# A change to a kernel

A Trainium2 kernel in raw Bass. Each change is traced through the code before it is run; then its result is given, and at the end why.

## The inputs

From the reference program:

~~~python
D_MODEL = 1024
BATCH = 1
SEQ = 1024
DEPTH = 2
DEC_BATCH = 8
DEC_SEQ = 8
PAST_LEN = 2048
PAGE_SIZE = 128
N_EVEN = (DEPTH + 1) // 2
N_ODD = DEPTH // 2
HEAD_DIM = 64
NSA_HEADS = 8
NSA_KV_HEADS = 2
NSA_GROUP = NSA_HEADS // NSA_KV_HEADS
CMP_BLOCK = 64
SEL_BLOCK = CMP_BLOCK
CMP_HIDDEN = 64
SEL_TOPK = 16
NSA_WINDOW = 512
SEL_FORCE = 1.0e4
SSM_HEADS = 8
SSM_HEAD_DIM = 64
SSM_D_INNER = SSM_HEADS * SSM_HEAD_DIM
SSM_GROUPS = 2
SSM_STATE = 128
SSM_CONV = 4
SSM_CHUNK = 128
SSM_CONV_DIM = SSM_D_INNER + 2 * SSM_GROUPS * SSM_STATE
SWA_HEADS = 16
SWA_KV_HEADS = 2
SWA_GROUP = SWA_HEADS // SWA_KV_HEADS
SWA_WINDOW = 128
FFN_HIDDEN = -(-8 * D_MODEL // (3 * 256)) * 256
Q_BLK = 128
RMS_EPS = 1e-6
NSA_WIDTH = NSA_HEADS * HEAD_DIM
NSA_KV_WIDTH = 2 * NSA_KV_HEADS * HEAD_DIM
EVEN_SPLITS = (NSA_WIDTH, NSA_KV_WIDTH, NSA_KV_WIDTH, NSA_KV_WIDTH, 3 * NSA_HEADS, SSM_D_INNER, SSM_CONV_DIM, SSM_HEADS)
EVEN_PROJ = sum(EVEN_SPLITS)
F32 = jnp.float32
~~~

The reference program's inputs, by name, type and shape:

~~~text
x_prompt: float32 [1, 1024, 1024]
x_sample: float32 [8, 8, 1024]
cache_nsa_cmp_kv: float32 [1, 160, 128, 2, 2, 64]
cache_nsa_slc_kv: float32 [1, 160, 128, 2, 2, 64]
state_nsa_win_kv: float32 [1, 8, 512, 2, 2, 64]
state_ssm: float32 [1, 8, 8, 64, 128]
state_ssm_conv: float32 [1, 8, 3, 1024]
state_swa_kv: float32 [1, 8, 128, 2, 2, 64]
page_table: int32 [8, 16]
norm_mix: float32 [2, 1024]
norm_ffn: float32 [2, 1024]
norm_final: float32 [1024]
w_in_even: float32 [1, 1024, 2848]
w_out_even: float32 [1, 1024, 1024]
cmp_pe_k: float32 [1, 64, 64]
cmp_w1_k: float32 [1, 64, 64, 64]
cmp_w2_k: float32 [1, 64, 64]
cmp_pe_v: float32 [1, 64, 64]
cmp_w1_v: float32 [1, 64, 64, 64]
cmp_w2_v: float32 [1, 64, 64]
ssm_conv_w: float32 [1, 4, 1024]
ssm_conv_b: float32 [1, 1024]
ssm_dt_bias: float32 [1, 8]
ssm_a_log: float32 [1, 8]
ssm_d: float32 [1, 8]
ssm_norm: float32 [1, 512]
w_in_odd: float32 [1, 1024, 1280]
w_out_odd: float32 [1, 1024, 1024]
swa_sinks: float32 [1, 16]
w_gate_up: float32 [2, 1024, 5632]
w_down: float32 [2, 2816, 1024]
~~~

## The kernel

This version passes the check below. Parts that the changes do not touch are left out, as marked.

~~~python
from contextlib import ExitStack
import numpy as np
import concourse.bass as bass
from concourse import mybir
F32 = mybir.dt.float32
F32R = mybir.dt.float32r
I32 = mybir.dt.int32
ALU = mybir.AluOpType
ACT = mybir.ActivationFunctionType
AX_X = mybir.AxisListType.X
P = 128
HALF = 64
D_MODEL = 1024
KC = D_MODEL // P
SEQ = 1024
NB = 8
DL = 8
TS = NB * DL
T = SEQ + TS
PT = SEQ // P
NT = PT + 1
# ... lines 22 to 30 left out
NCB = PAST // BLK
PCB = SEQ // BLK
# ... lines 33 to 40 left out
FFN = 2816
FC = FFN // P
FG = 4
# ... lines 44 to 48 left out
WCOL = 256
# ... lines 50 to 66 left out
def constants():
# ... lines 68 to 83 left out
    hh = p // PCB
# ... lines 85 to 137 left out
        self.engine, self.sem, self.n = engine, sem, 0
# ... lines 139 to 142 left out
def build(nc, d, const):
    ctx = ExitStack()
    with ctx:
# ... lines 146 to 148 left out
        def sem(name):
            if name not in sems:
                sems[name] = ctx.enter_context(nc.semaphore(name))
            return sems[name]
        x0, h0, kv0, q0, z0, b0, w0 = 0, 8704, 17408, 24536, 28888, 33240, 42160
        c0, d0, e0 = h0 + KC * T, h0 + 2 * KC * T, h0 + 3 * KC * T
# ... lines 155 to 162 left out
        h_hi, h_lo, r_d = spots[0:KC], spots[KC:2 * KC], spots[2 * KC:]
# ... lines 164 to 168 left out
        def at(start, *shape, parts=P):
            size = int(np.prod(shape))
            v = arena[0:parts, start:start + size]
            if len(shape) == 2:
                v = v.rearrange("p (a b) -> p a b", a=shape[0])
            if len(shape) == 3:
                v = v.rearrange("p (a b c) -> p a b c", a=shape[0], b=shape[1])
            if len(shape) == 4:
                v = v.rearrange("p (a b c e) -> p a b c e", a=shape[0], b=shape[1], c=shape[2])
            return v
        xT = at(x0, KC, T)
# ... lines 180 to 189 left out
        spot_b, spot_d = ([at(o + k * T, T, 1)[:, :, 0] for k in range(KC)] for o in (h0, d0))
        a_hi, a_lo, a_raw = r_d[:FG], r_d[FG:], spot_d[FG:]
        acc_sq = at(acc0, T, 1)[:, :, 0]
# ... lines 193 to 197 left out
        ones = sb("ones", [P, P])
        cols = sb("cols", [P, 84])
        row40 = sb("row40", [1, 40])
        eps_c = sb("eps_c", [P, 1])
        blocks = sb("blocks", [P, NB * NCB + NB * P])
# ... lines 203 to 205 left out
        rtok = sb("rtok", [P, NT])
# ... lines 207 to 218 left out
        ps = ctx.enter_context(nc.psum_tensor("ps", [P, 8, 512], F32))
# ... lines 220 to 224 left out
        unit_free = [sem("unit_free0"), sem("unit_free1")]
# ... lines 226 to 305 left out
        class Engine:
# ... lines 307 to 316 left out
            def after(self, name, n=1):
                v = self.count.get(name, 0)
                self.count[name] = v + n
                return v
# ... lines 321 to 327 left out
            def unit_start(self, s):
                if self.seen[s]:
                    self.e.wait_ge(unit_free[s], self.seen[s])
# ... lines 331 to 333 left out
            def unit_wait(self, s):
                self.seen[s] += 1
                self.e.wait_ge(unit_ready[s], self.seen[s])
        def gain(kind, l=0):
            return {"mix": KC * l, "ffn": 2 * KC + KC * l, "final": 4 * KC, "ssm": 5 * KC}[kind]
        CONV_W, CONV_B = 44, 76
# ... lines 340 to 401 left out
        def load(e, name, after=None):
            if after:
                e.wait_ge(stage_end, END[after])
            for dst, src in loads[name]:
                e.dma_start(dst, src).then_inc(sem(name), 16)
# ... lines 407 to 409 left out
        def store(e, dst, src):
            stores[0] += 1
            e.dma_start(dst, src).then_inc(stored, 16)
        def rows(x):
            return x.rearrange("t a g e -> t (a g e)")
        def tile_n(i):
            return P if i < PT else TS
        def toks(i):
            return slice(i * P, i * P + tile_n(i))
        rs_flat = rstd[:].rearrange("p a b -> p (a b)")[:, 0:T]
        PIECES = [("kv", m, i) for m in range(3) for i in range(NT)]
        for kind, units in (("x", XC), ("q", R0), ("z", R0)):
# ... lines 422 to 438 left out
        def step_wait(e, engine, name):
            e.wait_ge(sem(f"front_{engine}"), FRONT_STEPS[engine].index(name) + 1)
# ... lines 441 to 470 left out
        class Evict:
            def __init__(self, e, act):
                self.e, self.act, self.n = e, act, 0
            def __call__(self, count=1):
                for _ in range(count):
# ... lines 476 to 486 left out
                    if kind == "kv":
                        n = tile_n(i)
                        dst = kvt[0:n, i, (u - 1) * 256:u * 256] if u else xg[0][:, 1 + i] if i < PT else cmp_new
                        if u == 0:
                            copy(gd[0:n, i], src[0:n, WCOL:WCOL + 32])
                        copy(dst, src[0:n, 0:WCOL]).then_inc(done, 1)
# ... lines 493 to 501 left out
        def front_pe(pe, E):
            loaded(pe, "ident_in")
            piece = Pieces(pe, E)
            for step in range(NT + 2):
# ... lines 506 to 514 left out
                if step == 0:
                    loaded(pe, "setup_in")
                    step_wait(pe, "dve", "ones")
# ... lines 518 to 599 left out
        def front_dve(dve, E):
            v, ch = nc.vector, E.chain
            v.memset(eps_c[:], EPS)
            v.memset(ones[:], 1.0).then_inc(sem("front_dve"), 1)
# ... lines 604 to 616 left out
            dve.sem_inc(sem("front_dve"), 1)
            evict = Evict(dve, False)
            for step in range(NT + 2):
                if step < NT:
                    i, n = step, tile_n(step)
                    dve.wait_ge(sem("rtok"), i + 1)
# ... lines 623 to 721 left out
        def front_act(act, E):
            load(act, "table_in")
            load(act, "setup_in")
            step_wait(act, "dve", "ones")
            evict = Evict(act, True)
            for step in range(NT + 2):
                if step < NT:
# ... lines 729 to 731 left out
                    nc.scalar.activation(rtok[0:n, i:i + 1], rtok[0:n, i:i + 1], ACT.Sqrt, scale=1.0 / D_MODEL, bias=eps_c[0:n])\
                        .then_inc(sem("rtok"), 1)
# ... lines 734 to 742 left out
            step_wait(act, "dve", "cols")
            nc.scalar.activation(a_exp, a_exp, ACT.Exp)
            step_wait(act, "dve", "abs_dt")
            nc.scalar.activation(soft[1], soft[1], ACT.Exp, scale=-1.0).then_inc(sem("front_act"), 1)
# ... lines 747 to 752 left out
            for c in range(XC):
                evict(3)
                piece_evicted(act, FIRST["x"] + 3 * c + 2)
                for out, taps in conv_parts(c):
                    i = nc.scalar.activation(out, taps[0], ACT.Identity, scale=cols[:, CONV_W + c:CONV_W + c + 1],
                                             bias=cols[:, CONV_B + c:CONV_B + c + 1])
# ... lines 759 to 768 left out
        def hidden_act(act, batch):
            act.wait_ge(sem("w1_used"), (batch + 1) * W1_CHUNKS)
            step_wait(act, "dve", "pe_hid")
            for kv in range(2):
                i = nc.scalar.activation(hid[batch][:, kv], ps[:, kv, 0:2 * ROWS[batch]], ACT.Gelu_apprx_tanh,
                                         bias=pe_hid[:, kv:kv + 1])
# ... lines 775 to 831 left out
        def front_sp(sp, weights):
            load(sp, "ident_in")
            for i in range(NT):
                src = d["x_prompt"][0, i * P:(i + 1) * P] if i < PT else d["x_sample"].rearrange("b t n -> (b t) n")
                sp.dma_start(xin[i][0:tile_n(i)], src).then_inc(sem(f"x_in{(i + 1) // 2}"), 16)
# ... lines 837 to 1095 left out
        def ssm_pool(pool, E):
# ... lines 1097 to 1100 left out
            step_wait(pool, "dve", "final")
# ... lines 1102 to 1154 left out
        def window_load(e, b):
            src = d["state_nsa_win_kv"][0, b].rearrange("(j p) a g e -> p j a (g e)", p=P)
            for h, dst in enumerate((win_k[b], win_v[b])):
                e.dma_start(dst, src[:, :, h]).then_inc(sem(f"win_in{SEQ_SLOT[b]}"), 16)
        def attn_pe(pe, E):
            step_wait(pe, "dve", "final")
# ... lines 1161 to 1249 left out
        def attn_dve(dve, E):
            v, ch = nc.vector, E.chain
            dve.wait_ge(sem("kt_tr"), 1)
            v.tensor_copy(kS[:], ps[:, 0:3].rearrange("p b c -> p (b c)")[:, 0:T])
# ... lines 1254 to 1261 left out
            def score(u, g):
                _, i, br = UNITS[u]
                n = key_tiles(u)[1] * P
                bias = (bias_s, bias_w)[br]
# ... lines 1266 to 1270 left out
                v.tensor_tensor_reduce(sp3[u % 3][:, g, 0:n], scores(u, g), bias[:, g, bias.shape[2] - n:], -1.0, -NEG,
                                       ALU.add, ALU.min, negm[:, m:m + 1]).then_inc(sem("at_scored"), 1)
            def finish(ri):
# ... lines 1274 to 1277 left out
                ch(v.reciprocal(s, got[:, :, HD]))
# ... lines 1279 to 1285 left out
            def new_rows():
# ... lines 1287 to 1290 left out
                for g in range(G):
                    half = slice(g * HD, (g + 1) * HD)
# ... lines 1293 to 1295 left out
            for step in range(n_units + 4):
# ... lines 1297 to 1309 left out
                if step in Z_STEPS:
                    j = Z_STEPS.index(step)
# ... lines 1312 to 1314 left out
                    if j >= 2:
                        dve.wait_ge(sem("z_sq"), j)
                        v.tensor_tensor(z_sum, z_sum, xc[:, j - 1], ALU.add).then_inc(sem("z_summed"), 1)
        Z_STEPS = (8, 12, 16, 20, 24)
        z_sum = xc[:, 0]
        def attn_act(act, E):
            act.wait_ge(sem("kt_tr"), 2)
            nc.scalar.copy(kW, ps[:, 3:6].rearrange("p b c -> p (b c)")[:, 0:T]).then_inc(sem("kt_w"), 1)
            n_units = len(UNITS)
            def expo(u, g):
# ... lines 1325 to 1327 left out
                nc.scalar.activation(sp3[u % 3][:, g, 0:n], sp3[u % 3][:, g, 0:n], ACT.Exp, scale=-1.0,
                                     bias=negm[:, m:m + 1]).then_inc(sem("at_exp"), 1)
            def out(ri):
                r, i, _ = UNITS[2 * ri]
                act.wait_ge(sem("at_ot"), ri + 1)
                nc.scalar.copy(oN[:, r, toks(i)], ps[:, 6 + ri % 2, 384:512]).then_inc(sem("at_oT"), 1)
            for step in range(1, n_units + 5):
# ... lines 1335 to 1341 left out
                if step - 2 in Z_STEPS[:R0]:
                    j = Z_STEPS.index(step - 2)
                    act.wait_ge(sem("z_gated"), j + 1)
                    nc.scalar.activation(xc[:, j], zT[:, j], ACT.Square).then_inc(sem("z_sq"), 1)
# ... lines 1346 to 1352 left out
        def halves(places, keys, vals, pages):
            at_k, at_v = ([places[slot] + half * P for slot, half in which] for which in (keys, vals))
# ... lines 1355 to 1392 left out
        def turned(e, b):
            e.wait_ge(sem("dt_tr"), dgroups.index(("k", b, 4)) + 1)
# ... lines 1395 to 1425 left out
        def dec_pe(pe, E):
            loaded(pe, "dec_in")
            pe.wait_ge(sem("q_rows"), 1)
            for b in range(NB):
                part = slice(b % 2 * HD, (b % 2 + 1) * HD)
# ... lines 1431 to 1455 left out
            def score(b, j):
                part = slice(b % 2 * HD, (b % 2 + 1) * HD)
                group_copied(pe, dgroups.index(("k", b, j)))
# ... lines 1459 to 1464 left out
            def values(bp):
# ... lines 1466 to 1484 left out
                pair = [(b, slice(b % 2 * HD, (b % 2 + 1) * HD)) for b in (2 * bp, 2 * bp + 1)]
                selected, window, compressed = (slice(k * P, (k + 1) * P) for k in (1, 2, 3))
# ... lines 1487 to 1499 left out
            def turn_out(bp):
                pe.wait_ge(sem("dt_ob"), bp + 1)
                bank = group("o", bp, 0)
                nc.tensor.transpose(bank[:, 0:P], ob_dec[bp % 2], ident[:]).then_inc(sem("dt_tr"), 1)
            for j in range(5):
                turn_keys(0, j)
            for b in range(NB):
# ... lines 1507 to 1530 left out
                if b in (4, 6):
                    turn_out(b // 2 - 2)
                if b % 2 and b > 1:
                    values(b // 2 - 1)
            turn_out(2)
            values(3)
            turn_out(3)
        def copy_keys(act, b):
            for j in range(5):
                k = dgroups.index(("k", b, j))
# ... lines 1541 to 1545 left out
        def copy_probs(e, copy, which, bp):
            for j in range(6):
                if copied_by("p", j) != which:
                    continue
                k = dgroups.index(("p", bp, j))
# ... lines 1551 to 1559 left out
                i.then_inc(sem(f"dt_cp_{which}"), 1)
        def dec_act(act, E):
# ... lines 1562 to 1567 left out
            E.chain(nc.scalar.activation(rs_flat, rs_flat, ACT.Ln, scale=1.0 / SX, bias=eps_c[:]))
            nc.scalar.activation(rs_flat, rs_flat, ACT.Exp, scale=-0.5).then_inc(sem("dt_ce"), 1)
            for bp in range(NB // 2):
# ... lines 1571 to 1575 left out
                nc.scalar.activation(ds, ds, ACT.Exp, scale=-1.0, bias=small[:, 0:1], accum_out=small[:, 2:3])
                act.wait_ge(sem("dt_m"), 2 * bp + 2)
                nc.scalar.activation(dw, dw, ACT.Exp, bias=small[:, 1:2], accum_out=small[:, 3:4])\
# ... lines 1579 to 1585 left out
        def copy_out(act, bp):
            k = dgroups.index(("o", bp, 0))
            act.wait_ge(sem("dt_tr"), k + 1)
            for b in (2 * bp, 2 * bp + 1):
                for g in range(G):
                    half = slice(g * HD, (g + 1) * HD)
# ... lines 1592 to 1596 left out
        def dec_dve(dve, E):
            v, ch = nc.vector, E.chain
            dve.wait_ge(sem("z_total"), 1)
            for k, (a, b) in enumerate(SPLIT):
# ... lines 1601 to 1606 left out
            ch(v.tensor_tensor(pc, ps[:, 0, 0:P].rearrange("p (b n) -> p b n", b=4),
                               dec_cmp.unsqueeze(1).to_broadcast([P, 4, NCB]), ALU.add))
# ... lines 1609 to 1613 left out
            v.tensor_reduce(grow, gp.rearrange("p b (h k) -> p b k h", k=3), AX_X, ALU.add)
            dve.wait_ge(sem("dt_ce"), 1)
            ch(v.tensor_reduce(d4, pc, AX_X, ALU.add))
            ch(v.reciprocal(d4, d4))
# ... lines 1618 to 1629 left out
            ch(v.tensor_tensor(ra, ra, rb, ALU.add))
            ch(v.tensor_reduce(imp, ra, AX_X, ALU.add))
# ... lines 1632 to 1634 left out
            def finish(bp):
# ... lines 1636 to 1638 left out
                ch(v.scalar_tensor_tensor(out=o, in0=ps[:, 5, 2 * P:3 * P], scalar=small[:, 5:6], in1=o, op0=ALU.mult, op1=ALU.add))
                v.tensor_tensor(o, o, ps[:, 5, 3 * P:], ALU.add).then_inc(sem("dt_ob"), 1)
            for bp in range(NB // 2):
# ... lines 1642 to 1644 left out
                else:
                    dve.wait_ge(sem("dt_tr"), dgroups.index(("p", bp - 1, 5)) + 1)
                v.tensor_tensor(ds[:, NCB], ps[:, 5, 0:TS], dec_new[:, bp], ALU.add)
                i = v.tensor_tensor(dw[:, WIN0:], ps[:, 5, TS:2 * TS], dec_new[:, bp], ALU.add)
                if bp == 0:
                    ch(i)
                    i = v.tensor_scalar(selb[:, :, 0:NCB], ps[:, 5, 384:512].rearrange("p (b n) -> p b n", b=4), -NEG, NEG,
                                        ALU.mult, ALU.add)
                i.then_inc(sem("dt_read"), 1)
                v.tensor_tensor(ds[:, 0:NCB], ps[:, 0:4].rearrange("p a (b c) -> p (a b) c", c=BLK),
                                dec_off.unsqueeze(1).to_broadcast([P, NCB, BLK]), ALU.add)
                v.tensor_tensor(dw[:, 0:WIN0], ps[:, 4], dec_win, ALU.add).then_inc(sem("dt_read"), 1)
                dve.wait_ge(sem("dt_read"), 2 * bp + 2)
                if bp == 0:
                    ch(v.tensor_tensor(selb[:, :, 0:NCB], selb[:, :, 0:NCB], dec_blk.unsqueeze(1).to_broadcast([P, 4, NCB]),
                                       ALU.add))
                v.tensor_tensor_reduce(ds, ds, selb[:, bp].unsqueeze(2).to_broadcast([P, NCB + 1, BLK]), -1.0, -NEG,
                                       ALU.add, ALU.min, small[:, 0:1]).then_inc(sem("dt_m"), 1)
# ... lines 1663 to 1666 left out
                v.scalar_tensor_tensor(out=zT[:, bp], in0=zT[:, bp], in1=rs_flat, scalar=cols[:, gain("ssm") + bp:gain("ssm") + bp + 1],
# ... lines 1668 to 1671 left out
                ch(v.reciprocal(small[:, 4:6], small[:, 2:4]))
# ... lines 1673 to 1675 left out
        N_FFN = sum(e - f + D_MODEL // down_cols(f, e) for f, e in FGROUPS)
        YB = (4, 0, 2)
# ... lines 1678 to 1685 left out
        def split_panel(pe, E, cols):
            n = E.dense
            E.dense += 1
            pe.wait_ge(w_split, n + 1)
            return [x[n % WSLOTS].rearrange("p (k n) -> p k n", n=cols) for x in (w_hi, w_lo)]
        def panel_used(E, s):
            dense_done.append((unit_ready[s], E.seen[s]))
        def split_unit(pe, E, s, n, w_of, x_of, before=None):
            E.unit_start(s)
            order = [(kind, k) for k in range(n) for kind in ("hh", "hl", "lh")]
            for m, (kind, k) in enumerate(order):
                if before:
                    before(kind, k)
                (wh, wl), (xh, xl) = w_of(k), x_of(k)
                w, x = {"hh": (wh, xh), "hl": (wh, xl), "lh": (wl, xh)}[kind]
                for j, (a, b) in enumerate(SPLIT):
                    mm = nc.tensor.matmul(ps[:, 3 * s + j, 0:b - a], w, x[:, a:b], start=m == 0, stop=m == len(order) - 1)
            mm.then_inc(unit_ready[s], 1)
        def lead_pair(pe, E, w_of, x_of, before, between=None):
            parts = [[(kind, k) for k in range(KC) for kind in ("hh", "lh")], [("hl", k) for k in range(KC)]]
            for part, order in enumerate(parts):
                for s in range(2):
                    if part == 0:
                        E.unit_start(s)
                    for m, (kind, k) in enumerate(order):
                        if s == 0:
                            before(kind, k)
                        (wh, wl), (xh, xl) = w_of(s, k), x_of(k)
                        w, x = {"hh": (wh, xh), "hl": (wh, xl), "lh": (wl, xh)}[kind]
                        for j, (a, b) in enumerate(SPLIT):
# ... lines 1716 to 1719 left out
                    elif between:
                        between(s)
        def parts_ready(pe, E, hi, lo):
            b_hi, b_lo = E.after(hi, KC), E.after(lo, KC)
            def before(kind, k):
                if kind == "hh":
                    pe.wait_ge(sem(hi), b_hi + k + 1)
                if kind == "hl":
                    pe.wait_ge(sem(lo), b_lo + k + 1)
            return before
        def h_of_split(k):
            return h_hi[k], h_lo[k]
        def sums_pe(pe, E):
            pe.wait_ge(sem("acc_done"), E.after("acc_done") + 1)
            for k in range(2):
                mm = nc.tensor.matmul(ps[:, 6 + k], ones[:], acc_sq[:, 512 * k:512 * (k + 1)], start=True, stop=True)
            mm.then_inc(sem("sums"), 1)
        def late_sums_pe(pe, E, tokens=False):
            pe.wait_ge(sem("rs_done"), E.after("rs_done", 2) + 1)
            mm = nc.tensor.matmul(ps[:, 6, 0:TS], ones[:], acc_sq[:, SEQ:], start=True, stop=True)
            mm.then_inc(sem("sums"), 1)
            if tokens:
                token_sums_pe(pe, E)
        def token_sums_pe(pe, E):
            for i in range(NT):
                mm = nc.tensor.matmul(ps[0:tile_n(i), 7, i:i + 1], acc_sq[:, toks(i)], ones[:, 0:1], start=True, stop=True)
            mm.then_inc(sem("token_sums"), 1)
        def sums_act(act, E):
            act.wait_ge(sem("sums"), E.after("sums", 2) + 1)
            E.chain(nc.scalar.activation(rs_flat[:, 0:SEQ], ps[:, 6:8].rearrange("p b c -> p (b c)"), ACT.Ln,
                                         scale=1.0 / D_MODEL, bias=eps_c[:]))
            nc.scalar.activation(rs_flat[:, 0:SEQ], rs_flat[:, 0:SEQ], ACT.Exp, scale=-0.5).then_inc(sem("rs_done"), 1)
            act.wait_ge(sem("sums"), E.count["sums"])
            E.chain(nc.scalar.activation(rs_flat[:, SEQ:], ps[:, 6, 0:TS], ACT.Ln, scale=1.0 / D_MODEL, bias=eps_c[:]))
            nc.scalar.activation(rs_flat[:, SEQ:], rs_flat[:, SEQ:], ACT.Exp, scale=-0.5).then_inc(sem("rs_done"), 1)
        def token_sums_act(act, E):
            act.wait_ge(sem("token_sums"), E.after("token_sums") + 1)
            nc.scalar.activation(rtok[:, 0:PT], ps[:, 7, 0:PT], ACT.Ln, scale=1.0 / D_MODEL, bias=eps_c[:])
# ... lines 1758 to 1769 stand in the diff
        X_BACK = ((0, 1), (1, 4), (4, KC))
        def residual_dve(dve, E, g0=None, split=True, at_once=False, back=False):
            v = nc.vector
            def add_square(u):
                dve.wait_ge(sem("x_sq"), E.after("x_sq") + 1)
                if u:
                    E.chain(v.tensor_tensor(acc_sq, acc_sq, sq_part, ALU.add))
                    if u < KC - 1:
                        dve.sem_inc(sem("acc_added"), 1)
                if u == KC - 1:
                    dve.sem_inc(sem("acc_done"), 1)
            def low(u):
                dve.wait_ge(sem("h_hi"), E.after("h_hi") + 1)
                v.scalar_tensor_tensor(out=h_lo[u], in0=xT[:, u], scalar=cols[:, g0 + u:g0 + u + 1],
                                       in1=h_hi[u].bitcast(F32), op0=ALU.mult, op1=ALU.subtract).then_inc(sem("h_lo"), 1)
            for u in range(KC):
                E.unit_wait(u % 2)
                if back and u in [a for a, _ in X_BACK]:
                    dve.wait_ge(sem("x_back"), 16 * ([a for a, _ in X_BACK].index(u) + 1))
                for j, (a, b) in enumerate(SPLIT):
                    i = v.tensor_tensor(xT[:, u, a:b], xT[:, u, a:b], ps[:, 3 * (u % 2) + j, 0:b - a], ALU.add)
                i.then_inc(unit_free[u % 2], 1)
                if g0 is not None:
                    dve.wait_ge(unit_free[u % 2], E.seen[u % 2])
                    dve.sem_inc(sem("x_new"), 1)
                    if u:
                        add_square(u - 1)
                        if split and at_once:
                            low(u - 1)
            if g0 is not None:
                late = range(KC if split and not at_once else 0)
                for u in late[:2]:
                    low(u)
                add_square(KC - 1)
                for u in late[2:]:
                    low(u)
                if split and at_once:
                    low(KC - 1)
        OUT_FIRST = (0, KC - 1)
        def out_pe(pe, E, l):
            before = parts_ready(pe, E, "o_hi", "o_lo")
            for m in range(4):
                hi_w, lo_w = split_panel(pe, E, WCOL)
# ... lines 1813 to 1815 left out
                for s in range(2 if m else 0):
                    c = slice(s * P, (s + 1) * P)
                    split_unit(pe, E, s, KC, lambda k: (hi_w[:, k, c], lo_w[:, k, c]), lambda k: (o_hi[l][k], o_lo[l][k]))
                panel_used(E, 1)
        def out_act(act, E, l):
            for k in range(OUT_FIRST[l], KC):
                act.wait_ge(sem("o_hi"), l * KC + k)
                nc.scalar.copy(o_hi[l][k], o_of[l](k)).then_inc(sem("o_hi"), 1)
        def out_dve(dve, E, l):
            for k in range(OUT_FIRST[l], KC):
                dve.wait_ge(sem("o_hi"), l * KC + k + 1)
# ... lines 1827 to 1833 stand in the diff
                    hi, lo = split_panel(pe, E, WCOL)
                    if k == 0:
                        lead_pair(pe, E, lambda s, n: [w[:, n, s * P:(s + 1) * P] for w in (hi, lo)], h_of_split, first,
                                  lambda s: (sums_pe, late_sums_pe)[s](pe, E))
                    for s in range(2 if k else 0):
                        c = slice(s * P, (s + 1) * P)
                        split_unit(pe, E, s, KC, lambda n: (hi[:, n, c], lo[:, n, c]), h_of_split)
                    panel_used(E, 1)
                n = down_cols(f, e)
                hidden = E.after("hidden", e - f)
# ... lines 1844 to 1849 stand in the diff
                        cc = slice(u * P, (u + 1) * P)
                        split_unit(pe, E, u % 2, e - f, lambda n: (hi[:, n, cc], lo[:, n, cc]),
                                   lambda k: (a_hi[k], a_lo[k]), made if c == 0 and u == 0 else None)
                    panel_used(E, 1)
        def ffn_act(act, E):
            sums_act(act, E)
            for f, e in FGROUPS:
                for k in range(f, e):
                    act.wait_ge(sem("gate_scaled"), E.after("gate_scaled") + 1)
                    nc.scalar.activation(a_raw[k - f], a_raw[k - f], ACT.Silu).then_inc(sem("gate_act"), 1)
                    act.wait_ge(sem("hidden_raw"), E.after("hidden_raw") + 1)
                    nc.scalar.copy(a_hi[k - f], a_raw[k - f]).then_inc(sem("hidden_hi"), 1)
        def ffn_dve(dve, E, g0, split):
            v = nc.vector
            for f, e in FGROUPS:
                for k in range(f, e):
                    a = a_raw[k - f]
                    E.unit_wait(0)
                    if k == 0:
                        dve.wait_ge(sem("rs_done"), E.after("rs_done", 2) + 2)
                    for j, (p, q) in enumerate(SPLIT):
                        i = v.tensor_tensor(a[:, p:q], ps[:, j, 0:q - p], rs_flat[:, p:q], ALU.mult)
                    i.then_inc(unit_free[0], 1)
                    dve.wait_ge(unit_free[0], E.seen[0])
                    dve.sem_inc(sem("gate_scaled"), 1)
                    E.unit_wait(1)
                    dve.wait_ge(sem("gate_act"), E.after("gate_act") + 1)
                    for j, (p, q) in enumerate(SPLIT):
                        i = v.tensor_tensor(a[:, p:q], a[:, p:q], ps[:, 3 + j, 0:q - p], ALU.mult)
                    i.then_inc(unit_free[1], 1)
                    dve.wait_ge(unit_free[1], E.seen[1])
# ... lines 1881 to 1887 stand in the diff
        Q_UNITS = [("q", 0), ("kv", None), ("q", 2), ("q", 4), ("q", 6)]
        def proj1_pe(pe, E):
            first = parts_ready(pe, E, "h_hi", "h_lo")
            for kind, r in Q_UNITS:
                hi, lo = split_panel(pe, E, WCOL)
                if kind == "q":
                    if r == 0:
                        lead_pair(pe, E, lambda s, k: [w[:, k, s * P:(s + 1) * P] for w in (hi, lo)], h_of_split, first,
                                  lambda s: late_sums_pe(pe, E, True) if s else sums_pe(pe, E))
                    for s in range(2 if r else 0):
                        c = slice(s * P, (s + 1) * P)
                        split_unit(pe, E, s, KC, lambda k: (hi[:, k, c], lo[:, k, c]), h_of_split)
                    panel_used(E, 1)
                    if r == 2:
                        pe.wait_ge(sem("rtok_done"), 1)
# ... lines 1903 to 1906 left out
                    continue
                for i in range(NT):
                    s, t, n = i % 2, toks(i), tile_n(i)
                    E.unit_start(s)
                    for k in range(KC):
                        for m, (x, w) in enumerate(((h_hi, hi), (h_lo, hi), (h_hi, lo))):
# ... lines 1913 to 1916 left out
        def keys1_pe(pe, tiles):
            for i in tiles:
                n = tile_n(i)
                mm = nc.tensor.transpose(ps[:, 6 + i // 4 % 2, (i % 4) * P:(i % 4) * P + n], kvt1[0:n, i, 0:P], ident[0:n, 0:n])
            mm.then_inc(sem("kt1_tr"), 1)
        def proj1_act(act, E):
            sums_act(act, E)
            token_sums_act(act, E)
            E.pass_unit(0)
            for i in range(0, NT, 2):
                E.unit_wait(0)
                n = tile_n(i)
                nc.scalar.activation(kvt1[0:n, i], ps[0:n, 0, 0:WCOL], ACT.Copy, scale=rtok[0:n, i:i + 1])\
                    .then_inc(unit_free[0], 1)
# ... lines 1931 to 1934 left out
        def proj1_dve(dve, E):
            v = nc.vector
            dve.wait_ge(sem("rs_done"), E.after("rs_done", 2) + 2)
            dve.wait_ge(sem("rtok_done"), 1)
            for kind, r in Q_UNITS:
                if kind == "q":
                    for s in range(2):
                        E.unit_wait(s)
                        for j, (a, b) in enumerate(SPLIT):
                            i = v.scalar_tensor_tensor(out=qT1[:, r + s, a:b], in0=ps[:, 3 * s + j, 0:b - a],
                                                       scalar=HD ** -0.5, in1=rs_flat[:, a:b], op0=ALU.mult, op1=ALU.mult)
                        i.then_inc(unit_free[s], 1)
                    continue
                for i in range(1, NT, 2):
                    E.unit_wait(1)
                    v.tensor_scalar(kvt1[:, i], ps[:, 3, 0:WCOL], rtok[:, i:i + 1], None, ALU.mult).then_inc(unit_free[1], 1)
# ... lines 1951 to 1965 left out
        buf1 = at(e0 + NT * 256 + T, 1, WIN1)[:, 0]
# ... lines 1967 to 1975 left out
        POS = {kind: n for n, (kind, _) in enumerate(items) if kind != "unit"}
# ... lines 1977 to 1987 left out
        def swa_pe(pe, E):
            pe.wait_ge(sem("kt1"), 2)
            pe.wait_ge(unit_free[0], E.seen[0])
            pe.wait_ge(unit_free[1], E.seen[1])
            for n in range(N1 + 4):
                if n < N1:
# ... lines 1994 to 1996 left out
                    if kind == "unit":
                        r, i2 = U1[u]
                        for k in range(4):
                            i, g = 2 * i2 + k // 2, k % 2
                            half = slice(g * HD, (g + 1) * HD)
                            o = P if i == 0 else 0
                            c = (k // 2) * 2 * P
                            mm = nc.tensor.matmul(slot(n)[:, g, c + o:c + 2 * P],
                                                  qT1[half, r, toks(i)], kT1[half, (i - 1) * P + o:(i + 1) * P],
# ... lines 2006 to 2010 left out
                if u is not None:
                    r, i2 = U1[u]
                    after_attn(pe, "exp", u + 1)
                    for ii in range(2):
                        if u:
                            pe.wait_ge(sem(f"sw_copied{ii}"), u)
                        for k in range(4):
                            g, j = k // 2, k % 2
                            if i2 == 0 and ii == 0 and j == 0:
                                continue
# ... lines 2021 to 2046 left out
        def sample_pe(pe, kind, to8, bank):
# ... lines 2048 to 2056 left out
            for b in range(NB):
                if kind == "turn":
                    mm = nc.tensor.transpose(to8[:, b], raw1[:, b, 0:P], ident[:])
                elif kind == "old":
                    mm = nc.tensor.matmul(to8[:, b], qbd1[:, b], kb1[:, b], start=True, stop=True)
                elif kind == "new":
                    mm = nc.tensor.matmul(bank[:, b * TS:(b + 1) * TS], qbd1[:, b], kT1[:, SEQ:], start=True, stop=True)
                elif kind == "probs":
                    mm = nc.tensor.transpose(to8[:, b], sd1[:, b, 0:P], ident[:])
                elif kind == "probs_new":
# ... lines 2067 to 2071 left out
        def swa_copy(e, copy, u, ii):
# ... lines 2073 to 2076 left out
            dst = pt1[u % 2][:, 4 * ii:4 * ii + 4]
            if U1[u][1] == 0 and ii == 0:
                src, dst = src[:, 1::2], dst[:, 1::2]
            copy(dst, src).then_inc(sem(f"sw_copied{ii}"), 1)
        def swa_dve(dve, E):
            v, ch = nc.vector, E.chain
            loaded(dve, "bias1_in")
            for n in range(N1 + 4):
                u = unit_at(n - 4)
                if u is not None:
# ... lines 2087 to 2090 left out
                    ch(v.tensor_tensor(dn[:, 0:4], got[:, :, HD], dn[:, 4:8], ALU.add))
                    ch(v.reciprocal(dn[:, 0:4], dn[:, 0:4]))
# ... lines 2093 to 2099 left out
                if n == SAMPLE_SUM:
                    m, es, dn = small[:, 48:56], small[:, 56:64], small[:, 8:16]
                    dve.wait_ge(sem("sd_act"), 1)
                    ch(v.tensor_reduce(dn, sd1, AX_X, ALU.add))
                    ch(v.tensor_tensor(dn, dn, es, ALU.add))
                    v.reciprocal(dn, dn).then_inc(sem("sd_dve"), 1)
                if n >= N1:
                    continue
                kind, u = items[n]
                after_attn(dve, "qk", n + 1)
                if kind != "unit":
                    sample_dve(dve, E, kind, eight(slot(n)), slot(n)[:, 0])
                    continue
# ... lines 2113 to 2118 left out
                for k in range(4):
                    i, g = 2 * i2 + k // 2, k % 2
                    o, c = P if i == 0 else 0, (k // 2) * 2 * P
                    mm = v.tensor_tensor_reduce(s[:, k, o:], slot(n)[:, g, c + o:c + 2 * P], bias1[:, 2 * (r % 2) + g, o:], -1.0,
                                                sinks[:, r, g:g + 1], ALU.add, ALU.min, ng[:, k:k + 1])
# ... lines 2124 to 2127 left out
        def sample_dve(dve, E, kind, from8, bank):
# ... lines 2129 to 2131 left out
            elif kind == "old":
                loaded(dve, "raw1_in")
                i = v.tensor_tensor(sd1[:, :, 0:P], from8, buf1.unsqueeze(1).to_broadcast([P, NB, P]), ALU.add)
            elif kind == "new":
                i = v.tensor_tensor(sd1[:, :, P:], bank.rearrange("p (b t) -> p b t", b=NB), new1, ALU.add)
            elif kind == "probs":
                i = v.tensor_copy(pd1, from8)
            elif kind == "probs_new":
                i = v.tensor_copy(pn1, from8[0:TS])
            else:
                for g in range(G):
                    half = slice(g * HD, (g + 1) * HD)
                    src = from8[half].rearrange("p b (g r t) -> p b g r t", g=G, r=R1)
                    for b4 in range(2):
                        dst = oT1[half, :, SEQ + 32 * b4:SEQ + 32 * (b4 + 1)].rearrange("p r (b t) -> p b r t", b=4)
                        i = v.tensor_copy(dst, src[:, 4 * b4:4 * b4 + 4, g])
            i.then_inc(sem("sw_scored"), 1)
            if kind == "new":
# ... lines 2150 to 2153 left out
                v.tensor_scalar(es, m, -1.0, sink_col[:], ALU.mult, ALU.add).then_inc(sem("sd_dve"), 1)
        def swa_act(act, E):
            for n in range(N1 + 5):
# ... lines 2157 to 2170 left out
                if u is not None:
# ... lines 2172 to 2176 left out
                    for k in range(4):
                        o = P if i2 == 0 and k < 2 else 0
                        i = nc.scalar.activation(s1[u % 3][:, k, o:], s1[u % 3][:, k, o:], ACT.Exp, scale=-1.0,
                                                 bias=neg1[u % 3][:, k:k + 1])
# ... lines 2181 to 2183 left out
        def swa_pool(pool, E):
# ... lines 2185 to 2195 left out
            for g in range(G):
                half = slice(g * HD, (g + 1) * HD)
                i = nc.gpsimd.tensor_copy(qbd1[half, :, g * HD:(g + 1) * HD].rearrange("p b (r t) -> p b r t", r=R1),
                                          qT1[half, :, SEQ:].rearrange("p r (b t) -> p b r t", b=NB))
            i.then_inc(sem("sd_pool"), 1)
            pool.wait_ge(sem("sd_dve"), 1)
            nc.gpsimd.tensor_tensor(sd1, sd1, small[:, 48:56].unsqueeze(2).to_broadcast([P, NB, WIN1 + TS]), ALU.subtract)\
                .then_inc(sem("sd_pool"), 1)
            pool.wait_ge(sem("sd_dve"), 2)
            nc.gpsimd.tensor_tensor(sd1, sd1, small[:, 8:16].unsqueeze(2).to_broadcast([P, NB, WIN1 + TS]), ALU.mult)\
                .then_inc(sem("sd_pool"), 1)
            pool.wait_ge(sem("sw_scored"), POS["values"] + 1)
            for r in range(OUT_FIRST[1]):
                after_attn(pool, "oT", (r + 1) * (PT // 2))
# ... lines 2210 to 2249 stand in the diff
        def ffn_gain(l):
            return gain("mix", 1) if l == 0 else gain("final")
        @block.tensor
        def _(pe):
            E = Engine(pe, nc.tensor, "pe")
            front_pe(pe, E)
            attn_pe(pe, E)
            dec_pe(pe, E)
            E.end_stage("mix")
            out_pe(pe, E, 0)
            ffn_pe(pe, E)
# ... lines 2261 to 2268 stand in the diff
            E = Engine(act, nc.scalar, "act")
            front_act(act, E)
            attn_act(act, E)
            dec_act(act, E)
            E.end_stage("mix")
            out_act(act, E, 0)
            residual_act(act, E, gain("ffn", 0))
            ffn_act(act, E)
            residual_act(act, E, ffn_gain(0))
            E.seen = [E.seen[0] + KC // 2 + FC + len(FGROUPS) * KC // 2] * 2
            proj1_act(act, E)
            swa_act(act, E)
# ... lines 2281 to 2289 stand in the diff
            E = Engine(dve, nc.vector, "dve")
            front_dve(dve, E)
            attn_dve(dve, E)
            dec_dve(dve, E)
            E.end_stage("mix")
            out_dve(dve, E, 0)
            residual_dve(dve, E, gain("ffn", 0), back=True)
            ffn_dve(dve, E, ffn_gain(0), split=True)
            proj1_dve(dve, E)
            swa_dve(dve, E)
# ... lines 2300 to 2306 stand in the diff
            E = Engine(pool, nc.gpsimd, "pool")
            front_pool(pool, E)
            attn_pool(pool, E)
            dec_pool(pool, E)
            split_weights(pool, E, 1)
            E.end_stage("mix")
            split_weights(pool, E, DENSE0 - 1)
            swa_pool(pool, E)
            split_weights(pool, E, len(dense) - DENSE0)
            E.end_stage("dense")
            pool.wait_ge(stored, 16 * stores[0])
        @block.sync
        def _(sp):
            sent = [0]
            def weights(upto):
                while sent[0] < upto:
# ... lines 2323 to 2325 left out
                    for dst, src in panels[n](wp[n % SLOTS] if n else w_kv0):
                        sp.dma_start(dst, src).then_inc(w_ready[n % SLOTS], 16)
                    sent[0] += 1
            dense_sent = [0]
            def dense_weights(upto):
                while dense_sent[0] < upto:
# ... lines 2332 to 2335 left out
                    for dst, src in dense[n](w):
                        sp.dma_start(dst, src).then_inc(wd_ready[n % WSLOTS], 16)
# ... lines 2338 to 2343 left out
            for k, (a, b) in enumerate(X_BACK):
                if k:
                    sp.wait_ge(sem("x_back"), 16 * k)
                sp.dma_start(xT[:, a:b], d["x_spill"].rearrange("p (c t) -> p c t", c=KC)[:, a:b])\
                    .then_inc(sem("x_back"), 16)
            dense_weights(DENSE0 - 3)
            sp.wait_ge(sem("token_sums"), 1)
# ... lines 2351 to 2357 left out
            sp.wait_ge(sem("y_stored0"), 16 * (PT // 2 + 1))
# ... lines 2359 to 2362 left out
def kernel(**inputs):
# ... lines 2364 to 2376 left out
    d["x_spill"] = nc.dram_tensor("x_spill", (P, KC * T), F32).ap()
# ... lines 2378 to 2380 left out
~~~

## The check

Each version is built for the chip and then run in the instruction-level simulator with its race detector on. The run must end, and the outputs must be finite and agree with the reference within bounds. A version can fail by a data race, a semaphore race, a deadlock, NaN or inf, wrong values, a read of memory that it has not written, or a refusal by the build. The simulator fills memory that was never written with NaN and refuses most reads of bytes that still belong to an earlier tile.

## Change 1, to the kernel above

~~~diff
--- before.py
+++ after.py
@@ -1758,12 +1758,11 @@
             E.chain(nc.scalar.activation(rtok[0:TS, PT:], ps[0:TS, 7, PT:NT], ACT.Ln, scale=1.0 / D_MODEL, bias=eps_c[0:TS]))
             nc.scalar.activation(rtok[:, 0:PT], rtok[:, 0:PT], ACT.Exp, scale=-0.5)
             nc.scalar.activation(rtok[0:TS, PT:], rtok[0:TS, PT:], ACT.Exp, scale=-0.5).then_inc(sem("rtok_done"), 1)
-        def residual_act(act, E, g0, split=True):
+        def residual_act(act, E, g0):
             for u in range(KC):
                 act.wait_ge(sem("x_new"), E.after("x_new") + 1)
                 g = cols[:, g0 + u:g0 + u + 1]
-                nc.scalar.activation(h_hi[u] if split else spot_b[u], xT[:, u], ACT.Copy, scale=g)\
-                    .then_inc(sem("h_hi" if split else "hg"), 1)
+                nc.scalar.activation(h_hi[u], xT[:, u], ACT.Copy, scale=g).then_inc(sem("h_hi"), 1)
                 if u >= 2:
                     act.wait_ge(sem("acc_added"), E.after("acc_added") + 1)
                 nc.scalar.activation(sq_part if u else acc_sq, xT[:, u], ACT.Square).then_inc(sem("x_sq"), 1)
@@ -1827,7 +1826,7 @@
                 dve.wait_ge(sem("o_lo"), l * KC + k)
                 o = o_of[l](k)
                 nc.vector.tensor_tensor(o_lo[l][k], o, o_hi[l][k].bitcast(F32), ALU.subtract).then_inc(sem("o_lo"), 1)
-        def ffn_pe(pe, E):
+        def ffn_pe(pe, E, final=False):
             first = parts_ready(pe, E, "h_hi", "h_lo")
             for f, e in FGROUPS:
                 for k in range(f, e):
@@ -1844,6 +1843,11 @@
                 def made(kind, k, hidden=hidden):
                     if kind == "hh":
                         pe.wait_ge(sem("hidden_split"), hidden + k + 1)
+                if final and e == FC:
+                    hi, lo = split_panel(pe, E, n)
+                    final_pe(pe, E, lambda u, k: [w[:, k, u * P:(u + 1) * P] for w in (hi, lo)],
+                             lambda k: (a_hi[k], a_lo[k]), made)
+                    continue
                 for c in range(0, D_MODEL, n):
                     hi, lo = split_panel(pe, E, n)
                     for u in range(n // P):
@@ -1881,7 +1885,9 @@
                     v.tensor_tensor(a, a, rs_flat, ALU.mult).then_inc(sem("hidden_raw"), 1)
                     dve.wait_ge(sem("hidden_hi"), E.after("hidden_hi") + 1)
                     v.tensor_tensor(a_lo[k - f], a, a_hi[k - f].bitcast(F32), ALU.subtract).then_inc(sem("hidden_split"), 1)
-                if e == FC:
+                if e == FC and not split:
+                    final_dve(dve, E)
+                elif e == FC:
                     residual_dve(dve, E, g0, split, at_once=True)
                 else:
                     residual_dve(dve, E)
@@ -2210,40 +2216,127 @@
                 nc.gpsimd.tensor_copy(o_hi[1][r], oT1[:, r]).then_inc(sem("o_hi"), 1)
                 pool.wait_ge(sem("o_hi"), KC + r + 1)
                 nc.gpsimd.tensor_tensor(o_lo[1][r], oT1[:, r], o_hi[1][r].bitcast(F32), ALU.subtract).then_inc(sem("o_lo"), 1)
-        yo = [at(c0 + k * D_MODEL, D_MODEL, 1)[:, :, 0] for k in range(2)]
-        def store_pe(pe, E):
-            for i in range(NT):
-                n, b = tile_n(i), YB[i % 3]
-                if i == 0:
-                    pe.wait_ge(sem("hg"), KC)
-                    pe.wait_ge(unit_free[0], E.seen[0])
-                    pe.wait_ge(unit_free[1], E.seen[1])
-                if i >= 3:
-                    pe.wait_ge(sem("y_half0"), i - 2)
-                    pe.wait_ge(sem("y_half1"), i - 2)
+        FIN = ((0, 3 * P), (3 * P, 6 * P), (6 * P, T))
+        FIN_BANKS = ((4, 5), (6, 3))
+        OUT_AFTER = (3, 5, 7)
+        sq2 = [blocks[:, 3 * P * k:3 * P * (k + 1)] for k in range(2)]
+        yo = [at(c0 + k * D_MODEL, D_MODEL, 1)[:, :, 0] for k in range(NT)]
+        def fin_tiles(j):
+            return range(3 * j, 3 * j + 3)
+        def fin_roots(j):
+            return [(P, slice(3 * j, min(3 * j + 3, PT)))] + ([(TS, slice(PT, NT))] if j == 2 else [])
+        def final_pe(pe, E, w_of, x_of, made):
+            sums0 = E.after("acc_done", len(FIN))
+            def sums(j):
+                pe.wait_ge(sem("acc_done"), sums0 + j + 1)
+                if j:
+                    pe.wait_ge(sem("rtok_done"), 1 + j)
+                for i in fin_tiles(j):
+                    mm = nc.tensor.matmul(ps[0:tile_n(i), 7, i:i + 1], acc_sq[:, toks(i)], ones[:, 0:1], start=True, stop=True)
+                mm.then_inc(sem("token_sums"), 1)
+            def turn_out(i):
+                n = tile_n(i)
+                pe.wait_ge(sem("hg"), KC * (i // 3 + 1))
+                if i >= 2:
+                    pe.wait_ge(sem("y_half0"), i - 1)
+                    pe.wait_ge(sem("y_half1"), i - 1)
                 for c in range(KC):
-                    mm = nc.tensor.transpose(ps[0:n, b + c // 4, (c % 4) * P:(c % 4 + 1) * P],
+                    mm = nc.tensor.transpose(ps[0:n, FIN_BANKS[i % 2][c // 4], (c % 4) * P:(c % 4 + 1) * P],
                                              spot_b[c][:, toks(i)], ident[:])
                 mm.then_inc(sem("y_tr"), 1)
-                if i == 0:
-                    pe.wait_ge(sem("acc_done"), E.after("acc_done") + 1)
-                    token_sums_pe(pe, E)
-        def store_copy(e, scaled, which):
-            for i in range(NT):
-                n = tile_n(i)
-                if i == 0:
-                    e.wait_ge(sem("rtok_done"), 2)
-                e.wait_ge(sem("y_tr"), i + 1)
-                if i >= 2:
-                    e.wait_ge(sem(f"y_stored{i % 2}"), 16 * (i // 2))
-                scaled(yo[i % 2][0:n, which * 512:(which + 1) * 512], ps[0:n, YB[i % 3] + which], rtok[0:n, i:i + 1])\
-                    .then_inc(sem(f"y_half{which}"), 1)
+            for s in range(2):
+                pe.wait_ge(unit_free[s], E.seen[s])
+            for j, (a, b) in enumerate(FIN):
+                for u in range(KC):
+                    if j or u >= 3:
+                        pe.wait_ge(sem("fin_free"), KC * j + u - 2)
+                    order = [(kind, k) for k in range(2) for kind in ("hh", "hl", "lh")]
+                    for m, (kind, k) in enumerate(order):
+                        if j == 0 and u == 0:
+                            made(kind, k)
+                        (wh, wl), (xh, xl) = w_of(u, k), x_of(k)
+                        w, x = {"hh": (wh, xh), "hl": (wh, xl), "lh": (wl, xh)}[kind]
+                        mm = nc.tensor.matmul(ps[:, (KC * j + u) % 3, 0:b - a], w, x[:, a:b], start=m == 0, stop=m == 5)
+                    mm.then_inc(sem("fin"), 1)
+                    if j and u == 1:
+                        sums(j - 1)
+                    if j and u + 1 in OUT_AFTER:
+                        turn_out(fin_tiles(j - 1)[OUT_AFTER.index(u + 1)])
+            sums(2)
+            for i in fin_tiles(2):
+                turn_out(i)
+        def copy_tile(e, scaled, which, i):
+            n = tile_n(i)
+            e.wait_ge(sem("rtok_done"), 2 + i // 3)
+            e.wait_ge(sem("y_tr"), i + 1)
+            scaled(yo[i][0:n, which * 512:(which + 1) * 512], ps[0:n, FIN_BANKS[i % 2][which]], rtok[0:n, i:i + 1])\
+                .then_inc(sem(f"y_half{which}"), 1)
+        def final_dve(dve, E):
+            v = nc.vector
+            sq0 = E.after("x_sq", KC * len(FIN))
+            def scaled(o, i, r):
+                return v.tensor_scalar(o, i, r, None, ALU.mult)
+            def add_square(j, u):
+                a, b = FIN[j]
+                dve.wait_ge(sem("x_sq"), sq0 + KC * j + u + 1)
+                if u:
+                    v.tensor_tensor(acc_sq[:, a:b], acc_sq[:, a:b], sq2[u % 2][:, 0:b - a], ALU.add).then_inc(sem("acc_added"), 1)
+                    dve.wait_ge(sem("acc_added"), 3 * (KC - 2) + (KC - 1) * j + u)
+                if u == KC - 1:
+                    dve.sem_inc(sem("acc_done"), 1)
+            def roots(j):
+                dve.wait_ge(sem("fin_root"), j + 1)
+                for n, c in fin_roots(j):
+                    i = v.reciprocal(rtok[0:n, c], rtok[0:n, c])
+                i.then_inc(sem("rtok_done"), 1)
+            for j, (a, b) in enumerate(FIN):
+                for u in range(KC):
+                    dve.wait_ge(sem("fin"), KC * j + u + 1)
+                    v.tensor_tensor(xT[:, u, a:b], xT[:, u, a:b], ps[:, (KC * j + u) % 3, 0:b - a], ALU.add)\
+                        .then_inc(sem("fin_free"), 1)
+                    if u:
+                        add_square(j, u - 1)
+                    if j and u == 2:
+                        roots(j - 1)
+                    if j and u in OUT_AFTER:
+                        copy_tile(dve, scaled, 0, fin_tiles(j - 1)[OUT_AFTER.index(u)])
+                add_square(j, KC - 1)
+            roots(2)
+            for i in fin_tiles(2):
+                copy_tile(dve, scaled, 0, i)
+        def final_act(act, E):
+            g0 = ffn_gain(1)
+            add0 = E.after("acc_added", (KC - 1) * len(FIN))
+            sum0 = E.after("token_sums", len(FIN))
+            def scaled(o, i, r):
+                return nc.scalar.activation(o, i, ACT.Copy, scale=r)
+            def roots(j):
+                act.wait_ge(sem("token_sums"), sum0 + j + 1)
+                for n, c in fin_roots(j):
+                    i = nc.scalar.activation(rtok[0:n, c], ps[0:n, 7, c], ACT.Sqrt, scale=1.0 / D_MODEL, bias=eps_c[0:n])
+                i.then_inc(sem("fin_root"), 1)
+            for j, (a, b) in enumerate(FIN):
+                for u in range(KC):
+                    act.wait_ge(sem("fin_free"), KC * j + u + 1)
+                    if u:
+                        act.wait_ge(sem("acc_added"), add0 + (KC - 1) * j + max(u - 2, 0))
+                    nc.scalar.activation(sq2[u % 2][:, 0:b - a] if u else acc_sq[:, a:b], xT[:, u, a:b], ACT.Square)\
+                        .then_inc(sem("x_sq"), 1)
+                    nc.scalar.activation(spot_b[u][:, a:b], xT[:, u, a:b], ACT.Copy, scale=cols[:, g0 + u:g0 + u + 1])\
+                        .then_inc(sem("hg"), 1)
+                    if j and u == 2:
+                        roots(j - 1)
+                    if j and u in OUT_AFTER:
+                        copy_tile(act, scaled, 1, fin_tiles(j - 1)[OUT_AFTER.index(u)])
+            roots(2)
+            for i in fin_tiles(2):
+                copy_tile(act, scaled, 1, i)
         def store_sp(sp):
             for i in range(NT):
                 sp.wait_ge(sem("y_half0"), i + 1)
                 sp.wait_ge(sem("y_half1"), i + 1)
                 dst = d["y_prompt"][0, toks(i)] if i < PT else d["y_sample"].rearrange("b t n -> (b t) n")
-                sp.dma_start(dst, yo[i % 2][0:tile_n(i)]).then_inc(sem(f"y_stored{i % 2}"), 16)
+                sp.dma_start(dst, yo[i][0:tile_n(i)]).then_inc(sem(f"y_stored{i % 2}"), 16)
         o_of = {0: lambda k: oN[:, k] if k < R0 else zT[:, k - R0], 1: lambda k: oT1[:, k]}
         o_hi = {0: h_lo[0:6] + o_hi_end, 1: r_d}
         o_lo = {0: oz_lo, 1: h_lo}
@@ -2261,8 +2354,7 @@
             proj1_pe(pe, E)
             swa_pe(pe, E)
             out_pe(pe, E, 1)
-            ffn_pe(pe, E)
-            store_pe(pe, E)
+            ffn_pe(pe, E, final=True)
             E.end_stage("dense")
         @block.scalar
         def _(act):
@@ -2281,9 +2373,7 @@
             out_act(act, E, 1)
             residual_act(act, E, gain("ffn", 1))
             ffn_act(act, E)
-            residual_act(act, E, ffn_gain(1), split=False)
-            token_sums_act(act, E)
-            store_copy(act, lambda o, i, r: nc.scalar.activation(o, i, ACT.Copy, scale=r), 1)
+            final_act(act, E)
             E.end_stage("dense")
         @block.vector
         def _(dve):
@@ -2300,7 +2390,6 @@
             out_dve(dve, E, 1)
             residual_dve(dve, E, gain("ffn", 1))
             ffn_dve(dve, E, ffn_gain(1), split=False)
-            store_copy(dve, lambda o, i, r: nc.vector.tensor_scalar(o, i, r, None, ALU.mult), 0)
             E.end_stage("dense")
         @block.gpsimd
         def _(pool):
~~~

### Trace

1. Hunks in order.
 - `residual_act` loses `split`; it writes only `h_hi` and increments `h_hi`.
 - `ffn_pe` gains `final`; the last group takes one panel and calls `final_pe`, skipping the loop and `panel_used`.
 - `ffn_dve` calls `final_dve` when `e == FC and not split`.
 - `store_pe` and `store_copy` go. New are `FIN`, `FIN_BANKS`, `sq2` (in `blocks`), nine `yo` buffers, `final_pe`, `copy_tile`, `final_dve`, `final_act`, and semaphores `fin`, `fin_free`, `fin_root`.
 - `store_sp` reads `yo[i]`.
 - The engine blocks call the new functions.

2. Shapes. T = 1088, so `FIN` is (0,384), (384,768), (768,1088), each within one 512-column bank. `fin_tiles` gives 0-2, 3-5, 6-8, and tile 8 has 64 tokens (1024..1088). `fin_roots(2)` gives columns 6:8 on 128 rows and column 8 on 64 rows, so no unwritten PSUM row is read.

3. Does the one panel hold every `w[:, k, u*P:(u+1)*P]` for u to 7 and k to 1? FC = 22 and FG = 4 leave a last group of 2 if groups are cut in fours. A projection panel is KC*WCOL = 2048 columns, which is 2 x 1024. `FGROUPS` and `down_cols` are in left-out lines; the printed sizes agree with the new code. The skipped `panel_used` concerns the last panel, and no later panel needs that slot.

4. Semaphore bases. Three residuals with `g0` run first. `acc_done` stands at 3, and PE has consumed 3 in `sums_pe` (ffn, proj1, ffn), so `sums0` = 3. `x_sq` is 24 = `sq0`. `acc_added` rises for u = 1..6, so 18 = `3 * (KC - 2)`, and ACT's own count is 6 x 3 = 18. `token_sums` is 1 from proj1, and `rtok_done` is 1. `hg` is 0, since no earlier call had `split=False`. All bases agree.

5. Accumulation banks 0-2. Unit n = 8j+u uses bank n%3 and waits `fin_free >= n-2`. Unit 3 waits 1 (unit 0 read), unit 10 waits 8, unit 23 waits 21. Each is exactly the read of unit n-3. The first three units are covered by `pe.wait_ge(unit_free[s], E.seen[s])`, which also frees banks 3-5. Operand readiness comes from `made`: k=0 waits `hidden+1` and k=1 waits `hidden+2`, each at "hh" before "hl". Later units follow on the same queue, where the Trainium skill states that matmuls start and complete in program order.

6. Output banks. Even tiles use 4 and 5, odd tiles 6 and 3; sums use 7. Tile i waits `y_half0` and `y_half1 >= i-1`: tile 2 waits 1, tile 8 waits 7, which is the copy of tile i-2. Bank 6 was last read by ACT before `rs_done`, which DVE waits for before the hidden values that PE consumes. Bank 7: `sums(1)` waits `rtok_done >= 2`, which DVE raises after `fin_root` 1, hence after ACT's read. `sums(2)` waits 3. The skill raises a collision for two engines in one bank and quadrant; none of these pairs meets.

7. Can `sq2` be overwritten before DVE has added it? ACT at u waits 18+7j+max(u-2,0). At u=3 it needs 18+7j+1, the add of u=1 from the same half. At u=2 and u=1 it needs 18+7j, all of the previous j. DVE's add u raises 18+7j+u and waits for exactly that, ordering each `acc_sq` read after its own write. The Trainium skill warns that Vector's drain does not secure a same-engine read after write, and this wait supplies the ordering. `blocks` has more than 1024 columns, so 768 fit; its decode readers precede layer 1, with the remaining users unprinted.

8. `yo` addresses. c0 = 8704+8704 = 17408. Nine buffers of 1024 end at 26624, while d0 = 26112, so `yo[8]` enters d0 by 512 columns, the place of `a_hi[0]` if `r_d` lies there as `h_lo` lies at c0. Is that a race? The overlapping half is written by ACT (`which` = 1) after `y_tr >= 9`. That transpose is behind every final matmul on PE, and DVE's read of `a_hi` precedes `hidden_split`. Ordered. `h_lo` beneath the other buffers was last read by the gate and up matmuls, ahead of any `y_tr`.

9. `spot_b` lies over `h_hi`. ACT writes it after `fin_free >= 1`, thus after a final matmul issued behind all gate and up matmuls. `turn_out(i)` waits `hg >= 8*(i//3+1)`, meaning all eight chunks of that j.

10. Deadlock walk, j=1. PE u=1 runs `sums(0)`, needing `acc_done` 4; DVE gives it at the end of j=0, which needs only `fin` 8 and ACT's squares. PE u=2 turns out tile 0. DVE u=2 adds, raises `fin_free` 11, then waits `fin_root` 1. ACT at u=2 needs `fin_free` 11 and `acc_added` 25 (18+7), both met, then `token_sums` 2 from `sums(0)`. DVE raises `rtok_done` 2, and both copy tile 0 at u=3. PE u=6 waits `y_half` 1, already possible. At j=2, `turn_out(3)` waits 2, from u=5 of j=1.

11. Tail. PE `sums(2)` needs `acc_done` 6 and `rtok_done` 3, given at j=2 u=2. Tile 6 waits `y_half` 5 and tile 7 waits 6, raised by the loop's u=5 and u=7 copies. Tile 8 waits 7, the copy of tile 6, which needs `roots(2)` and `token_sums` 4, already issued. No cycle appears.

12. Numbers and stores. ACT takes sqrt(sum/1024 + eps) and DVE its reciprocal, equal to the former Ln/Exp root; the scalar is read after `rtok_done >= 2+i//3`. `y_stored0` gets tiles 0,2,4,6,8 = 80, matching `16 * (PT // 2 + 1)`. Each `yo` is written once, so dropping the per-slot wait leaves no reuse.

13. Legality: each DVE add has at most one PSUM input, and GpSimd touches none of these. xT chunks from the prior group are ordered by the `unit_free` waits in `ffn_dve`.

14. Every changed access closes. The riskiest is `yo[8]` over `a_hi[0]`, closed by `e.wait_ge(sem("y_tr"), i + 1)`. Residual doubt lies in the left-out panel widths and uses of `blocks`. The forecast is a pass.

Verdict before the run: it passes the check (chance of passing: 85 in 100).

### Result

The version passed the check. It also gave the right result on a Trainium2 chip.

## Why change 1 passed

A near version failed with a semaphore race:

~~~text
SemaphoreRace: Activation (I-19374) waits for semaphore $242 y_stored0 >= 16, which can be met by SP (I-27482) (incremented it to 16) and also by SP (I-27500) (incremented it to 64): on hardware the wait may pass after either.
~~~

From that version to this one:

~~~diff
--- before.py
+++ after.py
@@ -2221,5 +2221,5 @@
         OUT_AFTER = (3, 5, 7)
         sq2 = [blocks[:, 3 * P * k:3 * P * (k + 1)] for k in range(2)]
-        yo = [at(c0 + k * D_MODEL, D_MODEL, 1)[:, :, 0] for k in range(8)]
+        yo = [at(c0 + k * D_MODEL, D_MODEL, 1)[:, :, 0] for k in range(NT)]
         def fin_tiles(j):
             return range(3 * j, 3 * j + 3)
@@ -2270,7 +2270,5 @@
             e.wait_ge(sem("rtok_done"), 2 + i // 3)
             e.wait_ge(sem("y_tr"), i + 1)
-            if i >= len(yo):
-                e.wait_ge(sem("y_stored0"), 16)
-            scaled(yo[i % len(yo)][0:n, which * 512:(which + 1) * 512], ps[0:n, FIN_BANKS[i % 2][which]], rtok[0:n, i:i + 1])\
+            scaled(yo[i][0:n, which * 512:(which + 1) * 512], ps[0:n, FIN_BANKS[i % 2][which]], rtok[0:n, i:i + 1])\
                 .then_inc(sem(f"y_half{which}"), 1)
         def final_dve(dve, E):
@@ -2339,5 +2337,5 @@
                 sp.wait_ge(sem("y_half1"), i + 1)
                 dst = d["y_prompt"][0, toks(i)] if i < PT else d["y_sample"].rearrange("b t n -> (b t) n")
-                sp.dma_start(dst, yo[i % len(yo)][0:tile_n(i)]).then_inc(sem(f"y_stored{i % 2}"), 16)
+                sp.dma_start(dst, yo[i][0:tile_n(i)]).then_inc(sem(f"y_stored{i % 2}"), 16)
         o_of = {0: lambda k: oN[:, k] if k < R0 else zT[:, k - R0], 1: lambda k: oT1[:, k]}
         o_hi = {0: h_lo[0:6] + o_hi_end, 1: r_d}
~~~

The place that could most easily have broken is the ninth output tile. Nine tiles need nine buffers or a reuse wait; this version has `for k in range(NT)`, so each `yo[i]` is written once and no copy need wait for a store to finish.

The near version had eight buffers and, for tile 8, `e.wait_ge(sem("y_stored0"), 16)`. Stores of tiles 0, 2, 4, 6 and 8 all add 16 to `y_stored0`; that of tile 8 is issued after the wait, and for this wait the increments of the other four are not ordered among themselves. The message says the wait for 16 can be met by the SP instruction that brought it to 16 and by one that brought it to 64. So 16 need not mean that the store of `yo[0]` had landed; tile 8 could overwrite it. The rule is in the message, and the DMA page agrees: completion is not FIFO per issuing engine, and DMAs in flight sharing a semaphore can fill each other's count.

The ninth buffer costs room: 17408 + 9 × 1024 = 26624, past d0 = 26112. The line that covers this is `e.wait_ge(sem("y_tr"), i + 1)`: tile 8's transposes are queued behind every final matmul. `spot_d` starts at d0; whether `a_hi[0]` lies there too is in left-out lines. The remaining wait, `sp.wait_ge(sem("y_stored0"), 16 * (PT // 2 + 1))`, asks for 80, all five stores.

The trace in hindsight. The forecast was right. Steps 8 and 12 decide it: one buffer per tile, ordered by `y_tr`, and no per-slot store wait.

Step 5's "Each is exactly the read of unit n-3" holds on a recount, and so does step 6's "`sums(1)` waits `rtok_done >= 2`, which DVE raises after `fin_root` 1": `rtok_done` stands at 1 after proj1, and `roots(0)` brings it to 2.

Steps 3, 7 and 8 rested on left-out lines: the panel width, other users of `blocks`, and the place of `a_hi[0]`. The pass settles these for the simulator, and the right result on the chip agrees.

To carry over. When a change reuses an output buffer behind a DMA completion count, check whether several stores in flight share that semaphore; a partial count does not name which store landed unless every store it does not count is ordered after the wait or after the counted stores, while a buffer per tile needs no such wait but must clear its new neighbour or be ordered after that neighbour's users.
